# A change to a kernel

A Trainium2 kernel in raw Bass. Each change is traced through the code before it is run; then its result is given, and at the end why.

## The inputs

From the reference program:

~~~python
D_MODEL = 1024
BATCH = 1
SEQ = 512
DEPTH = 2
N_EVEN = (DEPTH + 1) // 2
N_ODD = DEPTH // 2
HG_HEADS = 4
HG_DK = 128
HG_DV = 128
HG_WIDTH = HG_HEADS * HG_DK
HG_CHUNK = 32
CV_CH = D_MODEL - HG_HEADS * HG_DV
CV_K = 31
IN_COLS = 4 * HG_WIDTH + 2 * CV_CH
POOL_WINDOWS = (2, 4, 8, 16)
POOL_GROUPS = len(POOL_WINDOWS)
POOL_CH = D_MODEL // POOL_GROUPS
MEM_LEN = 256
XA_HEADS = 4
XA_DH = D_MODEL // XA_HEADS
D_FF = -(-(8 * D_MODEL) // (3 * 256)) * 256
ALPHA = (2 * DEPTH) ** 0.25
BETA = (8 * DEPTH) ** -0.25
LN_EPS = 1e-5
RMS_EPS = 1e-6
N_A_LAYERS = DEPTH // 2
N_B_LAYERS = DEPTH - N_A_LAYERS
GLA_HEADS = 4
GLA_KEY_DIM = D_MODEL // 2
GLA_VAL_DIM = D_MODEL
GLA_HK = GLA_KEY_DIM // GLA_HEADS
GLA_HV = GLA_VAL_DIM // GLA_HEADS
GLA_GATE_RANK = 16
GLA_GATE_NORM = 16.0
GLA_CHUNK = 64
A_PROJ = 2 * GLA_KEY_DIM + 2 * GLA_VAL_DIM + GLA_GATE_RANK
SWA_HEAD_DIM = 64
SWA_Q_HEADS = D_MODEL // SWA_HEAD_DIM
SWA_GROUP = 8
SWA_KV_HEADS = SWA_Q_HEADS // SWA_GROUP
def setup_inputs(seed=0):
    out = dict(first_inputs(seed))
    for name, value in second_inputs(seed + 1).items():
        if name != "x":
            out[name + "_2"] = value
    return out
def setup_inputs(seed=0):
    import zlib
    import numpy as np
    out = dict(_drawn_inputs(seed))
    spreads = {}
    factors = {'lb_param': 4.502,
     'mem_ln_g': 8.0,
     'mem_ln_b': 3.469,
     'hg_norm_g': 8.0,
     'cv_b': 5.804,
     'cv_ln_g': 8.0,
     'cv_ln_b': 8.0,
     'pool_scale': 6.3,
     'a_onorm_2': 4.872,
     'kv_norm_2': 8.0,
     'b_sinks_2': 35.172,
     'ln_mlp_2': 3.784,
     'ln_final_2': 7.449}
    for name, (base, spread) in spreads.items():
        noise = np.random.default_rng([zlib.crc32(name.encode()), seed]).standard_normal(out[name].shape)
        drawn = base * np.exp(spread * noise) if base else spread * noise
        out[name] = __import__('jax').numpy.asarray(drawn.astype(out[name].dtype))
    for name, factor in factors.items():
        out[name] = (out[name] * factor).astype(out[name].dtype)
    return out
~~~

## The kernel

This version passes the check below. Parts that the changes do not touch are left out, as marked.

~~~python
import math
from contextlib import ExitStack
import numpy as np
import concourse.bass as bass
from concourse import mybir
F32 = mybir.dt.float32
F32R = mybir.dt.float32r
U32 = mybir.dt.uint32
ACT = mybir.ActivationFunctionType
ALU = mybir.AluOpType
AX = mybir.AxisListType
D, T, P = 1024, 512, 128
KT = D // P
TT = T // P
MEM = 256
MT = MEM // P
UNIT = 2048
FFN_CHUNKS = 2816 // 256
MLP_CHUNKS = 4096 // 256
TAPS = 31
HEADS = 4
ALPHA = 4.0 ** 0.25
# ... lines 23 to 28 stand in the diff
          ("ffn1", 3 * FFN_CHUNKS), ("glr", 1), ("gq", 2), ("gk", 2), ("gg", 4), ("gv", 4), ("go", 4),
          ("mlp0", 2 * MLP_CHUNKS), ("sk", 1), ("sv", 1), ("sq", 4), ("so", 4), ("mlp1", 2 * MLP_CHUNKS)]
UNITS = {}
N_UNITS = 0
for _name, _n in STAGES:
    UNITS[_name] = N_UNITS
# ... lines 35 to 42 left out
COL = {}
N_PARAMS = 0
for _name, _n in PARAMS:
# ... lines 46 to 52 stand in the diff
    CCOL[_name] = N_CONSTS
    N_CONSTS += _n
def rel_buckets():
    n = np.arange(128)
    large = 16 + (np.log(np.maximum(n, 1) / 16) / np.log(128 / 16) * 16).astype(np.int32)
    return np.where(n < 16, n, np.minimum(large, 31)).astype(np.int32)
def constants():
    c = np.zeros((128, N_CONSTS), np.float32)
    def put(name, a):
        c[:a.shape[0], CCOL[name]:CCOL[name] + a.shape[1]] = a
    i, j = np.arange(128)[:, None], np.arange(128)[None, :]
    put("ident", (i == j).astype(np.float32))
    put("flip", (i + j == 127).astype(np.float32))
    put("mask32", ((i <= j) & (i // 32 == j // 32)).astype(np.float32))
    put("mask64", ((i <= j) & (i // 64 == j // 64)).astype(np.float32))
# ... lines 68 to 74 stand in the diff
        dist = 255 - e
        hot[bucket[dist] if 0 <= dist < 128 else 32, e] = 1.0
    put("onehot", hot)
    return c
FILL = {}
def plan_banks():
    used, full = [0] * 8, [0] * 8
    def fill(key, bank, unit=None):
        FILL[key] = (bank, used[bank], 0, unit, full[bank] + 1, 0)
        used[bank] += 1
        full[bank] += unit is None
# ... lines 86 to 89 left out
        for key, b, unit in fills:
# ... lines 91 to 150 left out
        def step(h):
            if h < HEADS:
                fill((name, "s", h, 0), 4)
                fill((name, "s", h, 1), 5)
            if h >= 2:
                for d in range(2):
                    fill((name, "o", h - 2, d), 2 * (h % 2) + d)
            if 1 <= h <= HEADS:
                fill((name, "pT", h - 1, 0), 6)
                fill((name, "pT", h - 1, 1), 7)
# ... lines 161 to 201 left out
    pairs("g", 2), pairs("a1", 1), pairs("q", 2), token_pair("v", 0, TT)
    linear_attention("hg", HG_FILLER)
    norm("cvn")
    for l in range(2):
# ... lines 206 to 213 stand in the diff
        else:
            token_pair(FILLER["mixn1"], 0, MT)
        queries_ahead(f"xq{l}", cross(f"xa{l}"), HEADS + 2)
# ... lines 217 to 253 left out
    chunks("mlp1", False)
    norm("fin", False)
LOOP_TRIPS = {True: (FFN_CHUNKS - 1) // 2, False: (MLP_CHUNKS - 2) // 2}
# ... lines 257 to 262 stand in the diff
SO_FIRST = 13
plan_banks()
def at(i, per, c):
    return c if i is None else i * per + c
class Tally:
    def __init__(self, eng, sem):
        self.eng, self.sem, self.n, self.i, self.per = eng, sem, 0, None, 0
    def step(self, ins):
        ins.then_inc(self.sem, 1)
        self.n += 1
        return self.n
    def wait(self, n=None):
        self.eng.wait_ge(self.sem, at(self.i, self.per, self.n if n is None else n))
# ... lines 276 to 281 left out
class Seen:
    def __init__(self, eng, sems):
        self.eng, self.sems, self.n = eng, sems, {}
    def next(self, name, k=1):
        self.n[name] = self.n.get(name, 0) + k
        self.eng.wait_ge(self.sems[name], self.n[name])
    def skip(self, name, k):
        self.n[name] = self.n.get(name, 0) + k
SIGNALS = [
    "first_hi", "first_lo",
    "x_hi",
    "tile_ready",
# ... lines 294 to 299 left out
    "xn_ready",
# ... lines 301 to 303 left out
    "eb_ready", "kq_ready",
    "inter_done",
    "osq_ready", "y_ready",
# ... lines 307 to 313 stand in the diff
    "scaled",
    "kpad_ready",
    "out_ready",
]
def build(nc, x, mem, params, consts, table, w_gk2, sinks, w, out):
    scratch = nc.dram_tensor("rel_scratch", [16, 384], F32, kind="Internal").ap()
    with ExitStack() as ctx:
        def sb(stack, name, shape, dt=F32):
            return stack.enter_context(nc.sbuf_tensor(name, shape, dt))
        def new_sem(name):
            return ctx.enter_context(nc.semaphore(name))
        sem = {n: new_sem(n) for n in SIGNALS}
        first_half_loaded = new_sem("first_half_loaded")
        raw_loaded = [new_sem(f"raw_loaded{s}") for s in range(2)]
# ... lines 328 to 334 stand in the diff
        w_hi_ready, w_lo_ready, unit_used = new_sem("w_hi_ready"), new_sem("w_lo_ready"), new_sem("unit_used")
        bank_full = [new_sem(f"bank_full{b}") for b in range(8)]
        bank_free = [new_sem(f"bank_free{b}") for b in range(8)]
        act_steps, dve_steps, out_stored = new_sem("act_steps"), new_sem("dve_steps"), new_sem("out_stored")
        ones_ready = new_sem("ones_ready")
        prm = sb(ctx, "prm", [P, N_PARAMS])
        ident = sb(ctx, "ident", [P, P])
        ones = sb(ctx, "ones", [P, P])
        skb = sb(ctx, "skb", [P, 16])
        tab = sb(ctx, "tab", [33, 16])
        rtok = sb(ctx, "rtok", [P, TT])
        lbs = sb(ctx, "lbs", [P, 3, 4])
        lbm = sb(ctx, "lbm", [P, 4])
        lb0 = sb(ctx, "lb0", [P, 4])
        lb1 = sb(ctx, "lb1", [P, 4])
        rmax = sb(ctx, "rmax", [P, 2, TT])
        rsum = sb(ctx, "rsum", [P, 2, TT])
        rsnk = sb(ctx, "rsnk", [P, 2, TT])
# ... lines 353 to 362 stand in the diff
        xs = sb(ctx, "xs", [P, KT, T])
        xh = sb(ctx, "xh", [P, KT, T], F32R)
        alias = ExitStack()
        kend_hg = sb(alias, "kend_hg", [P, KT, T])[:, KT // 2:, :]
        alias.close()
        xl = sb(ctx, "xl", [P, KT, T], F32R)
        sum_x = sb(ctx, "sum_x", [P, T])
        sum_q = sb(ctx, "sum_q", [P, T])
        sq = sb(ctx, "sq", [P, 2, T])
# ... lines 372 to 392 left out
        keys, values = [mk, mk1], [mv, mv1]
        cross_mem = ExitStack()
        qf = sb(cross_mem, "qf", [P, KT, T])
        pr = sb(cross_mem, "pr", [P, 2, TT, MEM])
# ... lines 397 to 399 left out
        sil = sb(ffn_mem, "sil", [P, 2, T])
        fh = sb(ffn_mem, "fh", [P, 2, T])
        fhh = sb(ffn_mem, "fhh", [P, 2, 2, T], F32R)
# ... lines 403 to 412 stand in the diff
        mh = sb(second, "mh", [P, 2, 2, T])
        kend_gla = sb(alias, "kend_gla", [P, TT, 2 * P])[:, :, :]
        alias.close()
# ... lines 416 to 446 left out
        def bank(key):
            return banks[FILL[key][0]]
        def wait_full(eng, key, i=None):
            b, _, _, unit, n, per = FILL[key]
            if unit is None:
                eng.wait_ge(bank_full[b], at(i, per, n))
            else:
                eng.wait_ge(unit_used, at(i, per, unit + 1))
        def wait_free(eng, key, i=None):
            b, n, per = FILL[key][:3]
            if n:
                eng.wait_ge(bank_free[b], at(i, per, n))
        def wait_drained(eng, key, i=None):
            b, n, per = FILL[key][:3]
            eng.wait_ge(bank_free[b], at(i, per, n + 1))
# ... lines 462 to 467 left out
        def pair_keys(stage, n=4):
# ... lines 469 to 475 left out
        def _(sp):
            def load(s, n):
                sp.dma_start(w_raw[:, s, :], w[n, :, :]).then_inc(raw_loaded[s], 16)
            sp.dma_start(xs[:, 0:2, :], x[:, 0:2, :]).then_inc(x_loaded[0], 16)
            half = UNIT // 2
            sp.dma_start(w_raw[:, 0, 0:half], w[0, :, 0:half]).then_inc(first_half_loaded, 16)
            sp.dma_start(xs[:, 2:4, :], x[:, 2:4, :]).then_inc(x_loaded[1], 16)
            sp.dma_start(w_raw[:, 0, half:], w[0, :, half:]).then_inc(raw_loaded[0], 16)
            for c in range(2, 4):
                sp.dma_start(xs[:, 2 * c:2 * c + 2, :], x[:, 2 * c:2 * c + 2, :]).then_inc(x_loaded[c], 16)
            load(1, 1)
            with sp.Fori(1, N_UNITS // 2) as i:
                for s in range(2):
                    sp.wait_ge(w_lo_ready, i * 2 + (s - 1))
                    sp.dma_start(w_raw[:, s, :], w[bass.ds(i * 2 + s, 1), :, :].rearrange("a p n -> p (a n)"))\
                      .then_inc(raw_loaded[s], 16)
            for k in range(KT):
                sp.wait_ge(sem["out_ready"], k + 1)
                sp.dma_start(out[:, k, :], xs[:, k, :]).then_inc(out_stored, 16)
            sp.wait_ge(out_stored, 16 * KT)
        @block.gpsimd
        def _(pool):
            def const(dst, name, signal, rows=P):
                c = CCOL[name]
                pool.dma_start(dst, consts[0:rows, c:c + dict(CONSTS)[name]]).then_inc(signal, 16)
            pool.memset(ones[:, :], 1.0).then_inc(ones_ready, 1)
            pool.wait_ge(ones_ready, 1)
            pool.memset(cu[:, :, 0:TAPS - 1], 0.0).then_inc(ones_ready, 1)
            pool.dma_start(prm[:, :], params).then_inc(prm_loaded, 16)
            pool.wait_ge(x_loaded[3], 16)
            pool.dma_start(mk[:, :, :], mem).then_inc(mem_loaded, 16)
# ... lines 507 to 517 stand in the diff
            pool.wait_ge(ones_ready, 4)
            pool.dma_start(wgk[112:128, :], w_gk2).then_inc(wgk_loaded, 16)
            const(gmask[:, :], "mask64", gmask_loaded)
            const(scan64[:, :], "scan64", scan64_loaded)
            pool.wait_ge(unit_used, UNITS["mlp0"])
            const(kk[0:33, 0, 0:384], "onehot", onehot_loaded, 33)
            const(flip[:, :], "flip", flip_loaded)
# ... lines 525 to 530 left out
        def _(pe):
            seen = Seen(pe, sem)
            def mm(dst, a, b, start, stop):
                return pe.matmul(dst, a, b, start=start, stop=stop)
            def mm3(dst, a, b, start, stop):
                mm(dst, a[0], b[0], start, False)
                mm(dst, a[0], b[1], False, False)
                return mm(dst, a[1], b[0], False, stop)
            def full(ins, key):
                b, _, _, unit, _, _ = FILL[key]
                ins.then_inc(bank_full[b] if unit is None else unit_used, 1)
            def weights(c, lo, n):
                return w_hi[:, c % 2, lo:lo + n], w_lo[:, c % 2, lo:lo + n]
            def tile_ready(k):
                seen.next("tile_ready")
            def xtile(k):
                return xh[:, k, :], xl[:, k, :]
            def feature_unit(stage, j, src=xtile, n=T, ready=None):
                c = UNITS[stage] + j
                if c:
                    pe.wait_ge(w_lo_ready, c + 1)
# ... lines 552 to 560 left out
            def token_half(stage, p, half, src, tiles):
                c = UNITS[stage] + 2 * p + half
                pe.wait_ge(w_lo_ready, c + 1)
# ... lines 564 to 573 left out
                if half == 0:
                    last.then_inc(unit_used, 1)
            def layer_norm_sums(name, x_at, wait_tile, tiles=KT, all_tiles=False):
# ... lines 577 to 599 left out
            def xs_at(k):
                return xs[:, k, :]
            def residual_norm(name, keys_, all_tiles=False):
                layer_norm_sums(name, xs_at, lambda k: wait_drained(pe, keys_[k]), all_tiles=all_tiles)
# ... lines 604 to 617 left out
            def linear_attention(name, chunk, q, k, states, kend, kpad, v_at, dv, filler):
# ... lines 619 to 621 left out
                def unit(j):
# ... lines 623 to 705 left out
            def out_tiles(l, tiles):
                stage = f"xo{l}"
                c = UNITS[stage]
                if tiles[0] == 0:
                    pe.wait_ge(w_lo_ready, c + 1)
# ... lines 711 to 758 left out
            def chunks(name, ready):
# ... lines 760 to 762 left out
                def up(tag, c, i=None, ready=None):
                    for which in ("g", "u") if gate else ("u",):
                        pe.wait_ge(w_lo_ready, at(i, per, c + 1))
# ... lines 766 to 777 left out
                def down(tag, c, chunk, i=None):
                    pe.wait_ge(w_lo_ready, at(i, per, c + 1))
# ... lines 780 to 802 left out
            def first_ready(k):
                if k == 0:
                    seen.next("first_lo")
                if k == KT // 2:
                    pe.wait_ge(w_lo_ready, 1)
# ... lines 808 to 831 left out
            def mixed(j, tiles, ready=None):
                c = UNITS["mixo"] + j
                if tiles[0] == 0:
                    pe.wait_ge(w_lo_ready, c + 1)
                    for m in range(2):
                        wait_free(pe, ("mixo", j, m))
                for k in tiles:
                    if ready:
                        ready(k)
                    for m in range(2):
                        last = mm3(bank(("mixo", j, m))[:, :], weights(c, k * 256 + m * P, P), xtile(k), k == 0, k == KT - 1)
                        if k == KT - 1:
                            full(last, ("mixo", j, m))
            mixed(0, range(0, 3), tile_ready)
            layer_norm_sums("cvn", lambda k: cacc[:, k, :], lambda k: pe.wait_ge(sem["conv_ready"], k + 1), 4, all_tiles=True)
            mixed(0, range(3, 4), tile_ready)
            mixed(1, range(0, 4))
            mixed(0, range(4, KT), tile_ready)
            mixed(1, range(4, KT))
# ... lines 851 to 856 stand in the diff
                queries_ahead(f"xq{l}", cross_attention(l), HEADS + 2, tile_ready)
                out_tiles(l, range(4, KT))
                for j in range(1, 4):
                    feature_unit(f"xo{l}", j)
                residual_norm(f"xan{l}", pair_keys(f"xo{l}"))
                if l == 0:
                    filler(FILLER["xan0"])
                chunks(f"ffn{l}", tile_ready)
# ... lines 865 to 882 stand in the diff
            def first_queries(k):
                if k == 0:
                    pe.wait_ge(w_lo_ready, c + 2)
                    for m in range(2):
                        wait_free(pe, ("gq", 0, m))
                for m in range(2):
                    last = mm3(bank(("gq", 0, m))[:, :], weights(c + 1, k * 256 + m * P, P), xtile(k), k == 0, k == KT - 1)
# ... lines 890 to 921 left out
            pe.wait_ge(table_loaded, 16)
# ... lines 923 to 947 left out
            pe.wait_ge(w_lo_ready, c + 1)
# ... lines 949 to 1010 left out
            def half_unit(stage, j, m, tiles, src, ready=None):
                c = UNITS[stage] + j
                if tiles[0] == 0:
                    pe.wait_ge(w_lo_ready, c + 1)
# ... lines 1015 to 1041 left out
        def _(act):
            seen = Seen(act, sem)
            steps = Tally(act, act_steps)
            def give(ins, name):
                ins.then_inc(sem[name], 1)
            def split_hi(c, i=None, per=0):
                if c >= N_UNITS:
                    return
                act.wait_ge(raw_loaded[c % 2], at(i, 8 * per, 16 * (c // 2 + 1)))
                if c >= 2:
                    act.wait_ge(unit_used, at(i, per, c - 1))
                act.activation(w_hi[:, c % 2, :], w_raw[:, c % 2, :], ACT.Copy).then_inc(w_hi_ready, 1)
            def drain(key, dst, src, func=ACT.Copy, i=None, **kw):
                wait_full(act, key, i)
                free(act.activation(dst, src, func, **kw), key)
            def drain_pair(stage, j, dst, n=T, func=ACT.Copy, **kw):
                for m in range(2):
                    drain((stage, j, m), dst(m), bank((stage, j, m))[:, 0:n], func, **kw)
            def high(k, src, scale=None, dst=None):
                kw = {} if scale is None else {"scale": scale}
                give(act.activation((xh if dst is None else dst)[:, k, :], src, ACT.Copy, **kw), "x_hi")
# ... lines 1063 to 1066 left out
            def inverse_root(dst, name):
                steps.step(act.activation(dst, dst, ACT.Ln))
                steps.wait()
                give(act.activation(dst, dst, ACT.Exp, scale=-0.5), name)
            def mean_stats(name, n, count=T, split=None):
                if split:
                    split_hi(split)
                key = (name, "mean")
                wait_full(act, key)
                give(act.activation(mean[:, 0:count], bank(key)[:, 0:count], ACT.Copy, scale=1.0 / n), "mean_ready")
                free(act.activation(rstd[:, 0:count], bank(key)[:, 0:count], ACT.Square, scale=1.0 / n), key)
                seen.next("var_ready")
                inverse_root(rstd[:, 0:count], "rstd_ready")
# ... lines 1080 to 1086 stand in the diff
                        drain_pair(stage, j, lambda m: mk1[:, f + m, :], MEM)
                    else:
                        f = 512 * "ab".index(stage[3])
                        for t in range(MT * j):
                            drain((stage, 0, t), mv1[:, t * D + f:t * D + f + T], bank((stage, 0, t))[:, :])
                for k in range(KT):
# ... lines 1093 to 1098 stand in the diff
                    seen.next("zn_ready")
                    give(act.activation(xs[:, k, :], xs[:, k, :], ACT.Identity, scale=col(f"{param}_g{l}", k),
                                        bias=col(f"{param}_b{l}", k)), "xn_ready")
                    then(k)
            def behind(name):
                if name == "ffnn1":
                    return UNITS["gq"]
                return UNITS[FILLER[name]] + 1 if name in FILLER else None
            xn_made = [0]
            def own_xn():
                xn_made[0] += 1
                act.wait_ge(sem["xn_ready"], xn_made[0])
            def high_of_xs(k):
                own_xn()
                high(k, xs[:, k, :])
            def residual(keys, c0, n_units, norm, n=D, first=0, gain=None):
                for j in range(n_units):
                    if j >= first:
                        split_hi(c0 + j + 1)
                    for m in range(2):
                        k = 2 * j + m
                        wait_drained(act, keys[k])
# ... lines 1121 to 1131 left out
            def chunks(name, final_squares=True):
# ... lines 1133 to 1137 left out
                def up(tag, c, chunk, i=None):
                    if not (gate and tag == "first"):
                        split_hi(c + 1, i, per)
                    if gate:
                        for m in range(2):
                            key = (name, tag, "g", m)
                            drain(key, sil[:, m, :], bank(key)[:, :], ACT.Silu, i)
# ... lines 1145 to 1171 left out
            def linear_attention(name, chunk, b_, eb, kend, kpad, scale, dv, out_tile, filler, last_values, before_last=None):
# ... lines 1173 to 1180 left out
                def unit(j):
                    if filler:
# ... lines 1183 to 1187 left out
                        else:
                            for t in range(MT * (jj % 2)):
                                f = t * D + jj // 2 * T
                                drain((stage, jj // 2, t), mv[:, f:f + T], bank((stage, jj // 2, t))[:, :])
# ... lines 1192 to 1201 left out
                for h in range(HEADS):
# ... lines 1203 to 1219 left out
                    for d in range(dv):
                        drain((name, "o", h, d), out_tile(h, d), bank((name, "o", h, d))[:, :])
# ... lines 1222 to 1242 left out
            def cross_attention(l):
                name = f"xa{l}"
                def step(h):
                    if h >= 2:
                        key = (name, "pT", h - 2, 0)
                        drain(key, pT[:, h % 2, 0, :], bank(key)[:, :])
                    if h < HEADS:
                        seen.next("rowmax_ready")
                        for t in range(TT):
                            key = (name, "s", h, t // 2)
                            last = act.activation(pr[:, h % 2, t, :], bank(key)[:, (t % 2) * MEM:(t % 2 + 1) * MEM], ACT.Exp,
                                                  bias=rmax[:, h % 2, t:t + 1], accum_out=rsum[:, h % 2, t:t + 1])
                            if t % 2:
                                free(last, key)
                    if h >= 2:
                        for d in range(2):
                            key = (name, "o", h - 2, d)
                            wait_full(act, key)
                            high(2 * (h - 2) + d, bank(key)[:, :])
# ... lines 1262 to 1265 left out
            for half in range(2):
                a = slice(half * UNIT // 2, (half + 1) * UNIT // 2)
                act.wait_ge(raw_loaded[0] if half else first_half_loaded, 16)
                act.activation(w_hi[:, 0, a], w_raw[:, 0, a], ACT.Copy).then_inc(w_hi_ready if half else sem["first_hi"], 1)
# ... lines 1270 to 1307 left out
            steps.wait()
# ... lines 1309 to 1313 left out
            def values_out():
                for t in range(TT):
                    drain(("v", 0, t), hv[:, t, :], bank(("v", 0, t))[:, :])
# ... lines 1317 to 1325 left out
            for k in range(4):
                seen.next("zn_ready")
                steps.step(act.activation(cacc[:, k, :], cacc[:, k, :], ACT.Silu, scale=col("cv_g", k), bias=col("cv_lb", k)))
                steps.wait()
                high(4 + k, cacc[:, k, :])
            residual(pair_keys("mixo"), UNITS["mixo"], 4, None, first=1)
            for l in range(2):
# ... lines 1333 to 1336 left out
                queries_ahead(lambda j: j and split_hi(UNITS[f"xq{l}"] + j + 1),
                              lambda j: drain_pair(f"xq{l}", j, lambda m: qf[:, 2 * j + m, :], scale=0.0625),
                              cross_attention(l), HEADS + 2)
                residual(pair_keys(f"xo{l}"), UNITS[f"xo{l}"], 4, f"xan{l}")
                stage = FILLER.get(f"xan{l}")
                apply_norm("xa", l, high_of_xs, UNITS[stage or f"ffn{l}"], stage)
                act.preload_act_table_set("silu_and_others")
                chunks(f"ffn{l}")
# ... lines 1345 to 1365 stand in the diff
                square(k, xs[:, k, :])
            apply_norm("ffn", 1, first_rms, None)
            split_hi(UNITS["gq"] + 1)
            rms_stats("r0")
            split_hi(UNITS["gq"] + 2)
            for h in range(HEADS):
# ... lines 1372 to 1377 left out
                steps.wait()
                steps.step(act.activation(t, t, ACT.Exp, scale=-1.0))
                steps.wait()
# ... lines 1381 to 1391 left out
            def gated_values_out(p):
                for t in range(TT):
                    key = ("gv", p, t)
                    drain(key, gv[:, t, p * T:(p + 1) * T], bank(key)[:, :], scale=rtok[:, t:t + 1])
# ... lines 1396 to 1408 left out
            def drain_bias(m):
                key = ("bias", m)
                drain(key, bias[:, 2 * m:2 * m + 2, :], bank(key)[:, :].rearrange("p (h k) -> p h k", h=2), scale=-1.0)
# ... lines 1412 to 1421 left out
            def swa(it):
                if it >= 2:
                    lo = P if it % 2 == 0 else 0
                    for j in range(2):
                        key = ("swa", "pT", it - 2, j)
                        drain(key, spT[:, it % 2, j, lo:T], bank(key)[:, lo:T])
# ... lines 1428 to 1449 left out
            drain(("svT", 0), vt[:, :], bank(("svT", 0))[:, :])
# ... lines 1451 to 1457 left out
        def _(dve):
# ... lines 1459 to 1461 left out
            def give(ins, name):
                ins.then_inc(sem[name], 1)
                made[name] = made.get(name, 0) + 1
            def own(name):
                dve.wait_ge(sem[name], made[name])
            def split_lo(c, i=None, per=0):
                if c >= N_UNITS:
                    return
                dve.wait_ge(w_hi_ready, at(i, per, c + 1))
                dve.tensor_tensor(w_lo[:, c % 2, :], w_raw[:, c % 2, :], w_hi[:, c % 2, :].bitcast(F32), ALU.subtract)\
                   .then_inc(w_lo_ready, 1)
            def rest(k, src, gain=None, hi=None, lo=None):
                h, l = (xh if hi is None else hi)[:, k, :].bitcast(F32), (xl if lo is None else lo)[:, k, :]
                seen.next("x_hi")
                if gain is None:
                    return dve.tensor_tensor(l, src, h, ALU.subtract)
                return dve.scalar_tensor_tensor(l, src, gain, h, ALU.mult, ALU.subtract)
# ... lines 1479 to 1492 left out
            def xs_at(k):
# ... lines 1494 to 1502 left out
            def sums_behind(k, keys, has_mean):
                last = KT - SUMMED - 1
                for j in (k - 1, k) if k == last else (k - 1,):
                    if 1 <= j and k <= last:
                        wait_drained(dve, keys[j])
                        add_to_sums(j, has_mean, xs_at)
            def add(k, key, alpha=None, i=None):
# ... lines 1510 to 1514 left out
            def variance(name, n, count=T):
# ... lines 1516 to 1519 left out
                free(dve.scalar_tensor_tensor(r, bank(key)[:, 0:count], 1.0 / n, r, ALU.mult, ALU.subtract), key)
                wait_drained(dve, key)
                give(dve.tensor_scalar(r, r, 0.0, LN_EPS, ALU.max, ALU.add), "var_ready")
# ... lines 1523 to 1529 stand in the diff
                seen.next("mean_ready")
                centre(0)
                variance(name, n)
                for k in range(1, 4):
                    centre(k)
                if stage:
# ... lines 1536 to 1547 stand in the diff
                        split_lo(unit + 1)
                then(tiles - 1)
                if unit is not None and split_behind is None:
                    split_lo(unit + 3 if stage else unit + 1)
            def rest_of_xs(k):
                seen.skip("xn_ready", 1)
                give(rest(k, xs[:, k, :]), "tile_ready")
            def scale_residual():
# ... lines 1556 to 1558 left out
                steps.wait()
            def late_rest(gain, l):
                for k in range(KT):
                    give(rest(k, xs[:, k, :], col(f"{gain}_g{l}", k)), "tile_ready")
            def chunks(name, has_mean):
# ... lines 1564 to 1610 left out
                keys = last_down_keys(name)
# ... lines 1612 to 1615 left out
            def conv_taps(pair):
                done = [0, 0]
                for j in range(TAPS):
                    for m in range(2):
# ... lines 1620 to 1624 left out
                        else:
                            dve.wait_ge(dve_steps, done[m])
                            ins = dve.scalar_tensor_tensor(a, u, wj, a, ALU.mult, ALU.add)
# ... lines 1628 to 1637 left out
            def linear_attention(name, chunk, q, k, b_, eb, kend, mask, states, dv, out_tile, gate_at, gain_at, filler, after_first=None, before_last=None):
# ... lines 1639 to 1642 left out
                def prepare(h):
# ... lines 1644 to 1648 left out
                    steps.wait()
# ... lines 1650 to 1652 left out
                def unit(j):
# ... lines 1654 to 1656 left out
                def state_steps(h, t):
# ... lines 1658 to 1661 left out
                    for c in range(n):
# ... lines 1663 to 1669 left out
                        else:
                            ins = dve.scalar_tensor_tensor(to, states[:, (i % slots) * w_:(i % slots + 1) * w_],
# ... lines 1672 to 1675 left out
                        else:
                            steps.step(ins)
                            steps.wait()
                def normed(h):
                    seen.next("rstd_ready")
                    for d in range(dv):
                        o = out_tile(h, d)
                        steps.step(dve.tensor_tensor(o, o, rstd[:, :], ALU.mult))
                        steps.wait()
# ... lines 1685 to 1687 left out
                        give(rest(dv * h + d, out_tile(h, d)), "tile_ready")
# ... lines 1689 to 1731 left out
            def cross_attention(l):
                name = f"xa{l}"
                def step(h, unit=None):
                    if 2 <= h < HEADS + 2:
                        key = (name, "pT", h - 2, 1)
                        wait_full(dve, key)
                        free(dve.tensor_copy(pT[:, h % 2, 1, :], bank(key)[:, :]), key)
                    if 1 <= h <= HEADS:
                        g = h - 1
                        wait_drained(dve, (name, "s", g, 1))
                        wait_drained(dve, (name, "s", g, 0))
                        steps.step(dve.reciprocal(rinv[:, g % 2, :], rsum[:, g % 2, :]))
                        steps.wait()
                        for t in range(TT):
                            p_ = pr[:, g % 2, t, :]
                            last = dve.tensor_scalar(p_, p_, rinv[:, g % 2, t:t + 1], None, ALU.mult)
                        give(last, "p_ready")
                    if unit is not None:
                        split_lo(unit)
                    if h < HEADS:
                        for g in range(2):
                            key = (name, "s", h, g)
                            wait_full(dve, key)
                            m = rmax[:, h % 2, 2 * g:2 * g + 2]
                            last = dve.reduce_max(m, bank(key)[:, :].rearrange("p (t n) -> p t n", t=2), AX.X)
                        steps.step(last)
                        steps.wait()
                        m = rmax[:, h % 2, :]
                        give(dve.tensor_scalar(m, m, -1.0, None, ALU.mult), "rowmax_ready")
                    if h >= 3:
                        for d in range(2):
                            key = (name, "o", h - 3, d)
                            wait_full(dve, key)
                            free(rest(2 * (h - 3) + d, bank(key)[:, :]), key)
                return step
            for k in range(2):
                give(rest(k, xs[:, k, :]), "tile_ready")
            for half, ready in ((slice(0, UNIT // 2), "first_lo"), (slice(UNIT // 2, UNIT), None)):
# ... lines 1770 to 1773 left out
                dve.tensor_tensor(w_lo[:, 0, half], w_raw[:, 0, half], w_hi[:, 0, half].bitcast(F32), ALU.subtract)\
                   .then_inc(sem[ready] if ready else w_lo_ready, 1)
                if ready:
                    for k in range(2, 4):
                        give(rest(k, xs[:, k, :]), "tile_ready")
            for k in range(4, KT):
                give(rest(k, xs[:, k, :]), "tile_ready")
# ... lines 1781 to 1783 left out
            steps.wait()
            steps.step(dve.tensor_tensor(lbm[:, :], lbm[:, :], lbp[:, 2, :], ALU.max))
            steps.wait()
# ... lines 1787 to 1789 left out
            steps.wait()
            steps.step(dve.tensor_tensor(lbm[:, :], lbm[:, :], lbs[:, 2, :], ALU.add))
            steps.wait()
            steps.step(dve.reciprocal(lbm[:, :], lbm[:, :]))
            steps.wait()
            steps.step(dve.tensor_tensor(lb0[:, :], lbs[:, 0, :], lbm[:, :], ALU.mult))
            steps.wait()
# ... lines 1797 to 1839 left out
            steps.wait()
# ... lines 1841 to 1867 left out
            for l in range(2):
                stage = FILLER[f"mixn{l}"]
                normalise(f"mixn{l}", D, xs_at, KT, rest_of_xs, UNITS[stage], stage)
                step = cross_attention(l)
                split_lo(UNITS[f"xq{l}"] + 2)
                for h in range(HEADS + 3):
                    step(h, UNITS[f"xq{l}"] + 3 + h if h < 2 else None)
                residual(pair_keys(f"xo{l}"), UNITS[f"xo{l}"], 4, True, ALPHA)
                stage = FILLER.get(f"xan{l}")
# ... lines 1877 to 1928 stand in the diff
                add_to_sums(k, False, xs_at)
            normalise("ffnn1", D, xs_at, KT, first_rms, UNITS["glr"], split_behind=2)
            split_lo(UNITS["gq"] + 1)
            mean_square(("r0", "sq"), D)
# ... lines 1933 to 2006 left out
            dve.wait_ge(sinks_loaded, 16)
            steps.step(dve.tensor_scalar(nskb[:, :], skb[:, :], -1.0, None, ALU.mult))
            steps.wait()
            for m in range(8):
                wait_drained(dve, ("bias", m))
            def swa(it):
                if 1 <= it <= SWA_ITEMS:
                    g = it - 1
                    for j in range(2):
# ... lines 2016 to 2018 left out
                        steps.wait()
                        steps.step(dve.reciprocal(d_, d_))
                        steps.wait()
# ... lines 2022 to 2106 left out
    return np.concatenate([out[name] for name, _ in STAGES])
# ... lines 2108 to 2116 left out
    return np.concatenate([v[name].reshape(n, P) for name, n in PARAMS]).T
# ... lines 2118 to 2141 left out
~~~

## The check

Each version is built for the chip and then run in the instruction-level simulator with its race detector on. The run must end, and the outputs must be finite and agree with the reference within bounds. A version can fail by a data race, a semaphore race, a deadlock, NaN or inf, wrong values, a read of memory that it has not written, or a refusal by the build. The simulator fills memory that was never written with NaN and refuses most reads of bytes that still belong to an earlier tile.

## Change 1, to the kernel above

~~~diff
--- before.py
+++ after.py
@@ -23,6 +23,7 @@
 LN_EPS, RMS_EPS = 1e-5, 1e-6
 NEG = -1e30
 POOL_W = (2, 4, 8, 16)
+BAND = P + max(POOL_W)
 STAGES = [("ag0", 1), ("a0", 1), ("ag1", 1), ("f", 2), ("g", 2), ("a1", 1), ("q", 2), ("v", 2),
           ("mk0", 4), ("mv0", 4), ("mixo", 4), ("mk1a", 2), ("xq0", 4), ("xo0", 4), ("mk1b", 2),
           ("ffn0", 3 * FFN_CHUNKS), ("mv1a", 2), ("pool", 1), ("mv1b", 2), ("xq1", 4), ("xo1", 4),
@@ -46,7 +47,7 @@
     COL[_name] = N_PARAMS
     N_PARAMS += _n
 CONSTS = [("ident", 128), ("flip", 128), ("mask32", 128), ("mask64", 128), ("scan32", 512), ("scan64", 512),
-          ("invpos", 16), ("onehot", 384)]
+          ("window", 2 * 4 * 144), ("onehot", 384)]
 CCOL = {}
 N_CONSTS = 0
 for _name, _n in CONSTS:
@@ -68,7 +69,11 @@
     t = np.arange(512)
     put("scan32", np.broadcast_to((t % 32 != 0).astype(np.float32), (128, 512)))
     put("scan64", np.broadcast_to((t % 64 != 0).astype(np.float32), (128, 512)))
-    put("invpos", np.broadcast_to((1.0 / np.arange(1, 17)).astype(np.float32), (128, 16)))
+    i, j = np.arange(128)[:, None], np.arange(BAND)[None, :]
+    inside = [(i <= j) & (j < i + width) for width in POOL_W]
+    put("window", np.concatenate(
+        [near / np.float32(width) - (i == j) for near, width in zip(inside, POOL_W)]
+        + [near / np.minimum(j + 1, width).astype(np.float32) - (i == j) for near, width in zip(inside, POOL_W)], axis=1))
     hot = np.zeros((33, 384), np.float32)
     bucket = rel_buckets()
     for e in range(384):
@@ -206,8 +211,17 @@
         if l == 0:
             pairs("mixo", 4)
         else:
-            for m in range(KT):
-                fill(("pool", 0, m), (4 + m) % 8, UNITS["pool"] if m == KT - 1 else None)
+            def pool_values(g):
+                for half in range(2):
+                    fill(("pool", "z", g, half), 2 * ((g + 1) % 2) + half, UNITS["pool"] if 2 * g + half == KT - 1 else None)
+            def pool_means(g):
+                for m in (2 * g, 2 * g + 1):
+                    fill(("pool", 0, m), (6 + m) % 4 + 4)
+            pool_values(0)
+            for g in range(4):
+                if g < 3:
+                    pool_values(g + 1)
+                pool_means(g)
         norm(f"mixn{l}")
         if l == 0:
             pairs(FILLER["mixn0"], 2)
@@ -257,6 +271,7 @@
 FILLER = {"mixn0": "mk1a", "xan0": "mk1b", "ffnn0": "mv1a", "mixn1": "mv1b"}
 SUMMED = 2
 QUERIES_BEHIND = 2
+POOL_TILES = 4 * KT
 HG_FILLER = [("mk0", j) for j in range(4)] + [("mv0", j) for j in range(4)]
 SWA_ITEMS = 16
 SWA_QUERIES = range(12)
@@ -307,7 +322,6 @@
     "conv_ready",
     "rowmax_ready", "p_ready",
     "hh_ready", "h_ready", "hf_ready",
-    "pool_ready",
     "z_ready", "lsig_ready",
     "e_ready",
     "gate_ready",
@@ -328,7 +342,7 @@
         x_loaded = [new_sem(f"x_loaded{s}") for s in range(4)]
         mem_loaded, prm_loaded, ident_loaded = new_sem("mem_loaded"), new_sem("prm_loaded"), new_sem("ident_loaded")
         scan32_loaded, hmask_loaded = new_sem("scan32_loaded"), new_sem("hmask_loaded")
-        invpos_loaded, sinks_loaded, table_loaded = new_sem("invpos_loaded"), new_sem("sinks_loaded"), new_sem("table_loaded")
+        window_loaded, sinks_loaded, table_loaded = new_sem("window_loaded"), new_sem("sinks_loaded"), new_sem("table_loaded")
         wgk_loaded, scan64_loaded, gmask_loaded = new_sem("wgk_loaded"), new_sem("scan64_loaded"), new_sem("gmask_loaded")
         onehot_loaded, vec_stored, hankel_loaded = new_sem("onehot_loaded"), new_sem("vec_stored"), new_sem("hankel_loaded")
         flip_loaded = new_sem("flip_loaded")
@@ -353,10 +367,8 @@
         rinv = sb(ctx, "rinv", [P, 2, TT])
         hdec = sb(ctx, "hdec", [P, 2, 16])
         hmask = gmask = flip = sb(ctx, "mask", [P, P])
-        PAD = 16
-        invpos = sb(ctx, "invpos", [P, PAD])
         nskb = sb(ctx, "nskb", [P, 16])
-        sb(ctx, "row_pad", [P, 104])
+        sb(ctx, "row_pad", [P, 120])
         w_raw = sb(ctx, "w_raw", [P, 2, UNIT])
         w_hi = sb(ctx, "w_hi", [P, 2, UNIT], F32R)
         w_lo = sb(ctx, "w_lo", [P, 2, UNIT], F32R)
@@ -403,10 +415,9 @@
         fhl = sb(ffn_mem, "fhl", [P, 2, 2, T], F32R)
         ffn_mem.close()
         pool_mem = ExitStack()
-        pp = sb(pool_mem, "pp", [P, KT, T])
-        pa = sb(pool_mem, "pa", [P, KT, PAD + T])
-        pb = sb(pool_mem, "pb", [P, 2, PAD + T])
-        ptmp = sb(pool_mem, "ptmp", [P, 2, PAD])
+        zt = sb(pool_mem, "zt", [P, 4, TT, 2 * P])
+        sb(pool_mem, "pool_pad", [P, KT, T])
+        window = sb(pool_mem, "window", [P, 2, 4, BAND])
         pool_mem.close()
         first.close()
         second = ExitStack()
@@ -507,11 +518,12 @@
             const(sum_q[:, :], "scan32", scan32_loaded)
             const(hmask[:, :], "mask32", hmask_loaded)
             const(ident[:, :], "ident", ident_loaded)
-            const(invpos[:, :], "invpos", invpos_loaded)
             pool.dma_start(skb[:, :], sinks.partition_broadcast(P)).then_inc(sinks_loaded, 16)
             pool.wait_ge(ones_ready, 2)
             pool.memset(tab[32:33, :], NEG).then_inc(ones_ready, 1)
             pool.dma_start(tab[0:32, :], table[0:32, :]).then_inc(table_loaded, 16)
+            pool.wait_ge(unit_used, UNITS["xq0"])
+            const(window[:, :, :, :].rearrange("p a g t -> p (a g t)"), "window", window_loaded)
             pool.wait_ge(unit_used, UNITS["glr"])
             pool.wait_ge(ones_ready, 3)
             pool.memset(wgk[96:128, :], 0.0).then_inc(ones_ready, 1)
@@ -851,6 +863,36 @@
             for j in range(2, 4):
                 feature_unit("mixo", j)
             residual_norm("mixn0", pair_keys("mixo"))
+            def pool_values(g):
+                c = UNITS["pool"]
+                if g == 0:
+                    pe.wait_ge(w_lo_ready, c + 1)
+                for half in range(2):
+                    wait_free(pe, ("pool", "z", g, half))
+                for k in range(2):
+                    tile_ready(2 * g + k)
+                    h, l_ = xtile(2 * g + k)
+                    for half in range(2):
+                        key = ("pool", "z", g, half)
+                        for s in range(2):
+                            a = slice((2 * half + s) * P, (2 * half + s + 1) * P)
+                            last = mm3(bank(key)[:, s * 256:(s + 1) * 256], (h[:, a], l_[:, a]),
+                                       weights(c, (2 * g + k) * 256, 256), k == 0 and s == 0, k == 1 and s == 1)
+                        if k == 1:
+                            full(last, key)
+            def pool_means(g):
+                for half in range(2):
+                    wait_drained(pe, ("pool", "z", g, half))
+                for m in range(2):
+                    key = ("pool", 0, 2 * g + m)
+                    wait_free(pe, key)
+                    for t in range(TT):
+                        last = mm(bank(key)[:, t * P:(t + 1) * P], zt[:, g, t, m * P:(m + 1) * P],
+                                  window[:, 1 if t == 0 else 0, g, 0:P], True, t == 0)
+                        if t:
+                            last = mm(bank(key)[:, t * P:t * P + BAND - P], zt[:, g, t - 1, m * P:(m + 1) * P],
+                                      window[:, 0, g, P:BAND], False, True)
+                    full(last, key)
             for l in range(2):
                 filler(FILLER[f"mixn{l}"])
                 wait_drained(pe, ("mv0", 1, 1) if l == 0 else ("mk1b", 1, 1))
@@ -865,18 +907,13 @@
                 residual_norm(f"ffnn{l}", last_down_keys(f"ffn{l}"))
                 if l == 0:
                     filler(FILLER["ffnn0"])
-                    c = UNITS["pool"]
-                    pe.wait_ge(w_lo_ready, c + 1)
-                    for m in range(KT):
-                        g = m // 2
-                        if m % 2 == 0:
-                            seen.next("tile_ready", 2)
-                        wait_free(pe, ("pool", 0, m))
-                        for k in range(2):
-                            last = mm3(bank(("pool", 0, m))[:, :], weights(c, (2 * g + k) * 256 + (m % 2) * P, P),
-                                       xtile(2 * g + k), k == 0, k == 1)
-                        full(last, ("pool", 0, m))
-                    residual_norm("mixn1", [("pool", 0, m) for m in range(KT)], all_tiles=True)
+                    pool_values(0)
+                    pe.wait_ge(window_loaded, 16)
+                    for g in range(4):
+                        if g < 3:
+                            pool_values(g + 1)
+                        pool_means(g)
+                    residual_norm("mixn1", [("pool", 0, m) for m in range(KT)])
             c = UNITS["glr"]
             pe.wait_ge(w_lo_ready, c + 1)
             wait_free(pe, ("glr", 0, 0))
@@ -1080,7 +1117,7 @@
             def rms_stats(name):
                 wait_drained(act, (name, "sq"))
                 inverse_root(rstd[:, :], "rstd_ready")
-            def apply_norm(param, l, then, n, stage=None):
+            def apply_norm(param, l, then, n, stage=None, between=None):
                 def copy_out(j):
                     if stage[:2] == "mk":
                         f = 4 * "ab".index(stage[3]) + 2 * j
@@ -1093,6 +1130,8 @@
                     if stage is None:
                         if k == 4 and n is not None:
                             split_hi(n + 1)
+                    elif between:
+                        between(k, copy_out)
                     elif k in (1, 4):
                         copy_out(k // 3)
                         split_hi(n + 2 + k // 3)
@@ -1345,21 +1384,45 @@
                 act.preload_act_table_set("natural_log_exp_and_others")
                 mean_stats(f"ffnn{l}", D, split=behind(f"ffnn{l}"))
                 if l == 0:
-                    def pool_input(k):
-                        own_xn()
-                        give(act.activation(pa[:, k, PAD:], xs[:, k, :], ACT.Copy), "x_hi")
-                        if k >= 2 and k % 2 == 0:
-                            pooled(k // 2 - 1)
-                    def pooled(g):
-                        for k in (2 * g, 2 * g + 1):
-                            seen.next("pool_ready")
-                            high(k, pp[:, k, :])
-                            give(act.activation(xs[:, k, :], xs[:, k, :], ACT.Copy, scale=ALPHA), "scaled")
-                    apply_norm("ffn", 0, pool_input, UNITS[FILLER["ffnn0"]], FILLER["ffnn0"])
-                    pooled(3)
-                    for k in range(KT):
+                    n = UNITS[FILLER["ffnn0"]] + 2
+                    seen.skip("tile_ready", POOL_TILES)
+                    def values_out(g):
+                        for half in range(2):
+                            key = ("pool", "z", g, half)
+                            drain(key, zt[:, g, 2 * half:2 * half + 2, :],
+                                  bank(key)[:, :].rearrange("p (t n) -> p t n", t=2))
+                    def scaled(k):
+                        seen.next("tile_ready")
+                        give(act.activation(xs[:, k, :], xs[:, k, :], ACT.Copy, scale=ALPHA), "scaled")
+                    def pool_square(k):
                         wait_drained(act, ("pool", 0, k))
                         square(k, xs[:, k, :])
+                    def between(k, copy_out):
+                        if k == 2:
+                            split_hi(n)
+                        if k == 4:
+                            copy_out(1)
+                            values_out(0)
+                        if k == 6:
+                            values_out(1)
+                    apply_norm("ffn", 0, high_of_xs, n - 2, FILLER["ffnn0"], between)
+                    split_hi(n + 1)
+                    scaled(0)
+                    scaled(1)
+                    values_out(2)
+                    scaled(2)
+                    scaled(3)
+                    pool_square(0)
+                    pool_square(1)
+                    values_out(3)
+                    scaled(4)
+                    scaled(5)
+                    pool_square(2)
+                    pool_square(3)
+                    scaled(6)
+                    scaled(7)
+                    for k in range(4, KT):
+                        pool_square(k)
             def first_rms(k):
                 own_xn()
                 high(k, xs[:, k, :], col("mix2_g0", k))
@@ -1523,7 +1586,7 @@
             def mean_square(key, n):
                 wait_full(dve, key)
                 free(dve.tensor_scalar(rstd[:, :], bank(key)[:, :], 1.0 / n, RMS_EPS, ALU.mult, ALU.add), key)
-            def normalise(name, n, x_at, tiles, then, unit=None, stage=None, split_behind=None):
+            def normalise(name, n, x_at, tiles, then, unit=None, stage=None, split_behind=None, split_ahead=None):
                 centred = {}
                 def centre(k):
                     centred[k] = steps.step(dve.tensor_tensor(x_at(k), x_at(k), mean[:, :], ALU.subtract))
@@ -1536,12 +1599,14 @@
                     split_lo(unit + 1)
                 seen.next("rstd_ready")
                 for k in range(tiles):
-                    if stage and k == 2:
+                    if stage and k == 2 and split_ahead is None:
                         split_lo(unit + 2)
                     steps.wait(centred[k])
                     give(dve.tensor_tensor(x_at(k), x_at(k), rstd[:, :], ALU.mult), "zn_ready")
                     if k + 4 < tiles:
                         centre(k + 4)
+                    if k == split_ahead:
+                        split_lo(unit + 2)
                     if k:
                         then(k - 1)
                     if k == split_behind:
@@ -1877,52 +1942,14 @@
                 normalise(f"xan{l}", D, xs_at, KT, rest_of_xs, UNITS[stage or f"ffn{l}"], stage)
                 chunks(f"ffn{l}", True)
                 if l == 0:
-                    dve.memset(pa[:, :, 0:PAD], 0.0)
-                    steps.step(dve.memset(pb[:, :, 0:PAD], 0.0))
-                    dve.wait_ge(invpos_loaded, 16)
-                    def pool(k):
-                        seen.skip("xn_ready", 1)
-                        seen.next("x_hi")
-                        if k % 2 == 0:
-                            if k:
-                                pooled(k // 2 - 1)
-                            return
-                        g = k // 2
-                        width = POOL_W[g]
-                        a, b = pa[:, 2 * g:2 * g + 2, :], pb[:, :, :]
-                        if width >= 8:
-                            for m in range(2):
-                                steps.step(dve.tensor_tensor_scan(b[:, m, PAD:], ones[:, 0:1].broadcast_to([P, T]), a[:, m, PAD:],
-                                                                  0.0, ALU.mult, ALU.add))
-                            steps.wait()
-                            steps.step(dve.tensor_tensor(a[:, :, PAD:], b[:, :, PAD:], b[:, :, PAD - width:PAD + T - width],
-                                                         ALU.subtract))
-                        shift = 1
-                        while width < 8 and shift < width:
-                            steps.wait()
-                            steps.step(dve.tensor_tensor(b[:, :, PAD:], a[:, :, PAD:], a[:, :, PAD - shift:PAD + T - shift], ALU.add))
-                            a, b = b, a
-                            shift *= 2
-                        steps.wait()
-                        steps.step(dve.tensor_tensor(ptmp[:, :, 0:width], a[:, :, PAD:PAD + width],
-                                                     invpos[:, 0:width].unsqueeze(1).broadcast_to([P, 2, width]), ALU.mult))
-                        steps.step(dve.scalar_tensor_tensor(pp[:, 2 * g:2 * g + 2, :], a[:, :, PAD:], 1.0 / width,
-                                                            xs[:, 2 * g:2 * g + 2, :], ALU.mult, ALU.subtract))
-                        steps.wait()
-                        for k in (2 * g, 2 * g + 1):
-                            give(dve.tensor_tensor(pp[:, k, 0:width], ptmp[:, k % 2, 0:width], xs[:, k, 0:width], ALU.subtract), "pool_ready")
-                    def pooled(g):
-                        for k in (2 * g, 2 * g + 1):
-                            give(rest(k, pp[:, k, :]), "tile_ready")
-                    normalise("ffnn0", D, xs_at, KT, pool, UNITS[FILLER["ffnn0"]], FILLER["ffnn0"])
-                    pooled(3)
+                    normalise("ffnn0", D, xs_at, KT, rest_of_xs, UNITS[FILLER["ffnn0"]], FILLER["ffnn0"], split_ahead=3)
                     keys = [("pool", 0, m) for m in range(KT)]
                     for k in range(KT):
                         seen.next("scaled")
                         wait_full(dve, keys[k])
                         free(dve.scalar_tensor_tensor(xs[:, k, :], bank(keys[k])[:, :], col("pool_s", k), xs[:, k, :],
                                                       ALU.mult, ALU.add), keys[k])
-                        sums_behind(k, keys, False)
+                        sums_behind(k, keys, True)
             def first_rms(k):
                 seen.skip("xn_ready", 1)
                 give(rest(k, xs[:, k, :], col("mix2_g0", k)), "tile_ready")
~~~

### Trace

1. Hunks in order.
 - `BAND = 144`. The constant `invpos` becomes `window`, 1152 columns, built as two sets of four 128x144 bands.
 - Bank plan: `("pool","z",g,half)` on banks 0-3, `("pool",0,m)` on banks 4-7. The unit mark moves to z(3,1).
 - `POOL_TILES = 32`. The signal `pool_ready` goes. `window_loaded` replaces `invpos_loaded`.
 - SBUF: `invpos` (16) is removed and `row_pad` goes from 104 to 120. `zt`, `pool_pad`, `window` replace `pp`, `pa`, `pb`, `ptmp`.
 - Pool queue: the window DMA runs behind `unit_used >= UNITS["xq0"]`.
 - PE: `pool_values` and `pool_means`. `residual_norm("mixn1")` loses `all_tiles=True`.
 - ACT: `between` hook, `values_out`, `scaled`, `pool_square`.
 - DVE: `split_ahead`. The pooling code goes, and `sums_behind(..., True)` comes in.

2. Is the algebra the same? The old code formed (mean minus x), then multiplied by the weights. The new code multiplies first, and pooling over tokens commutes with that. For j in 0..127, `(i <= j) & (j < i + width)` picks tokens j-width+1..j inside the block. Columns 128..143 pick tokens of block t-1 for the first 16 tokens of block t, and 16 covers the widest reach, 15. Block 0 uses set 1 with `np.minimum(j + 1, width)`, the old `invpos` edge. The identity is subtracted once, since i==j never holds for j >= 128. The subtraction is float minus bool, which numpy allows. Width: 8*144 = 1152 = `2 * 4 * 144`.

3. Shapes. Stationary `h[:, a]` is 128 tokens and the moving weights are 256 columns, so the output is [tokens, 256]. Two s values fill 512 columns, one bank. The drain views it as (t n) with t=2 into `zt[:, g, 2*half:2*half+2, :]`. In the means, stationary `zt` is 128 tokens x 128 features and the moving window is 128 or 16 columns. Both are F32 in SBUF. The old weight offset `(2g+k)*256+(m%2)*128` is the same data cut in halves.

4. Do the starts inside one bank damage partial sums? In z, k=0,s=0 starts and clears the bank's bits. s=1 has no start, finds clear bits and overwrites. k=1 finds set bits and adds. In the means, t=1 starts at columns 128..255, which clears all bits but no data. The 16-column matmul then hits columns 128..143, just set, and adds. t=0's columns receive nothing more. The Trainium skill's PSUM page says `first_mm` clears bits over the bank and leaves the data, so this is right.

5. Plan against issue order. The plan has z0, z1, m0, z2, m1, z3, m2, m3; PE runs the same sequence. Z banks are 2,3 / 0,1 / 2,3 / 0,1. Mean banks are 6,7,4,5,6,7,4,5. `full` on z(3,1) with k=1 is PE's last read of the pool weights, and it increments `unit_used`. It is the one pool key with a unit, so the count rises once.

6. Does the memory of `window` hold anything live from xq0 on? `zt` is 4096 floats and `pool_pad` 4096, so `window` spans 8192..9343. `qf` (4096) and `pr` (2048) are printed; `pT[:, h % 2, 0/1, :]` implies 2048, total 8192. The ffn set is 1024+1024+2048+2048 = 6144. Neither reaches the window if the omitted lines 397-399 hold only `pT`. The old pool set was 4096+4224+1056+32 = 9408 and the new one is 9344. Earlier tensors at that place cannot be seen; the DMA waits until all mixer and `mk1a` units have been used.

7. `zt` overlays `sil`, `fh`, `fhh`. ACT's first write to `zt` follows `wait_full` of z0, a PE signal after all ffn0 down matmuls, which themselves waited on the DVE products. Later `qf` for l=1 is written after xq1 results, which PE issues after the means. Matmuls complete in order.

8. Weight splits. With mv1a at u, pool is n=u+2. Old: `split_hi(u+2)` at k=1 and `split_hi(u+3)` at k=4. New: k=2, and after the loop. `copy_out(0)` for "mv1a" is `range(0)`, so dropping it loses nothing. DVE: `split_lo(u+2)` at k=3 needs ACT at k=2, which of DVE's steps in this norm loop needs only zn 1,2. `split_lo(u+3)` comes after `then(7)`, and ACT reaches `split_hi(n + 1)` with no DVE wait past x_hi 8. No cycle.

9. ACT k=4 blocks in `values_out(0)`. PE needs tiles 0,1 (DVE k=1,2), w_lo n+1 (DVE k=3) and banks 2,3, for which any mv1a use is drained by the `copy_out(1)` just before. At k=6, z1 needs tiles 2,3; DVE gives tile 3 at k=4, needing x_hi 4. Closed.

10. Tail. Means(0) needs z0 drained, then DVE add 0 needs `scaled` 1: issued. z2 needs tiles 4,5 and banks 2,3. Pool_square(0),(1) wait on adds 0,1. z3 needs z1 drained and means(1) issued, neither blocked by ACT. Means(2) needs z2 drained and adds 0,1 done. DVE k=4 needs scaled 5, which ACT issues before pool_square(2). DVE k=5 adds sums 4 and 5, needing squares 4 and 5; ACT gets there after scaled 8 with no PE wait other than means(2). Means(3) needs z3 drained, placed before scaled(4). No cycle, including a two-slot `sq`: square 2 needs the sum done at DVE k=2, square 4 the sum at k=3.

11. Is the skip of 32 right, as `scaled` overwrites `xs` in place? Printed `tile_ready` gives: 8 input tiles, 4 in `linear_attention`, 8 at mixn0, 8 at xan0. PE takes `tile_ready` for all 8 mixed tiles, so 4 conv gives exist. The sum is 32; cross attention's `rest` calls signal a bank. Tile k's wait is therefore 33+k, after DVE's read of `xs[k]`. ACT's own read of `xs[k]` in `high` is covered by the same wait, since DVE's `rest` waited for its `x_hi` first, and its write was awaited by `own_xn`.

12. x_hi counts: ACT gives 8 and DVE takes 8; both fell from 16. `xn_ready` skips stay 8. `tile_ready` on PE stays 8, now one by one.

13. Norm sums. `residual_norm` without `all_tiles` pairs elsewhere with a DVE `True` (xan0, ffn0). Both sides change together; the bodies are omitted. The old `steps` waits go with the buffers they guarded.

14. Forecast: no fault follows from the printed lines. The riskiest access is `scaled(k)` overwriting `xs[k]`, closed by `seen.skip("tile_ready", POOL_TILES)` with the count of 32. What remains is the window's placement above the omitted cross buffers. The version should pass.

Verdict before the run: it passes the check (chance of passing: 84 in 100).

### Result

The version passed the check. It also gave the right result on a Trainium2 chip.

## Why change 1 passed

A near version deadlocked:

~~~text
DeadlockException: Deadlock detected!
simulate(): machine quiescent with 17 timeline(s) still parked — deadlock:
  core 0 I-10385: parked on SemWait { wait: SyncWait { sync_type: semaphore, id: 135, ant_name: Some("scaled"), wait_mode: sem_ge_imm, wait_value: Some(1), wait_reg: None }, receive_overhead_ns: 11 }
  core 0 I-119: parked on SemWait { wait: SyncWait { sync_type: semaphore, id: 162, ant_name: Some("unit_used"), wait_mode: sem_ge_imm, wait_value: Some(115), wait_reg: None }, receive_overhead_ns: 8 }
[cut]
~~~

From that version to this one:

~~~diff
--- before.py
+++ after.py
@@ -272,5 +272,5 @@
 SUMMED = 2
 QUERIES_BEHIND = 2
-POOL_TILES = 5 * KT
+POOL_TILES = 4 * KT
 HG_FILLER = [("mk0", j) for j in range(4)] + [("mv0", j) for j in range(4)]
 SWA_ITEMS = 16
~~~

The easiest place to break is ACT's in-place `give(act.activation(xs[:, k, :], xs[:, k, :], ACT.Copy, scale=ALPHA), "scaled")`. DVE's `rest_of_xs` still reads `xs[:, k, :]`. The direct guard is `seen.next("tile_ready")`, whose base is `seen.skip("tile_ready", POOL_TILES)`.

From the code, `tile_ready` is raised 32 times before the pooling norm: 8 for the input tiles, 8 for the mixed tiles, 8 in mixn0 and 8 in xan0. `4 * KT` is 32, so `scaled(k)` waits for 33+k, the increment attached to DVE's read of tile k.

With `5 * KT` the base is 40. The norm raises the count only to 40, while `scaled(0)` waits for 41. DVE's next step is `seen.next("scaled")`, which needs 1. That matches the park on `scaled` at `wait_value: Some(1)`. ACT's partner wait is not in the kept part of the message, so it is likely from the code. The park on `unit_used` at 115 is the Pool queue at `UNITS["glr"]`, which is 115: a bystander.

The deciding rule comes from the code: a monotone count must start from the number of earlier increments. With a base that is too low this wait would no longer cover the read by itself; that side was not run.

The trace in hindsight. The forecast was right. Step 11 decided it: it recounted 32 earlier increments and reached the wait of 33+k. Steps 9 and 10 hold: their order of drains, adds and squares gives no cycle, and the clean run agrees. Step 6 left open the window's place above the omitted cross buffers, and step 13 the omitted sum bodies. The passing run shows no fault from either. Step 10's two-slot `sq` order and step 9's mv1a banks also rested on left-out lines. Step 11 inferred the four convolution gives from the PE's eight waits.

To carry over. When an engine starts waiting on a semaphore that others have already raised many times, recount every earlier increment and compare it with the skipped base: too high a base can wait for an increment that never comes, and too low a base no longer covers the read it should guard.
